# A change to a kernel

A Trainium2 kernel in raw Bass. Each change is traced through the code before it is run; then its result is given, and at the end why.

## The inputs

From the reference program:

~~~python
D_MODEL = 1024
BATCH = 1
SEQ = 1024
DEPTH = 2
HEAD_DIM = 64
N_HEADS = D_MODEL // HEAD_DIM
N_HEADS_A = N_HEADS // 2
N_HEADS_B = N_HEADS - N_HEADS_A
N_HEADS_C = N_HEADS
IDX_HEADS = 16
IDX_DIM = 64
TOPK_MAX = 256
DIL_PATTERNS = ((128, 1), (512, 4), (2048, 16))
Q_BLOCK = 128
D_FF = 2816
CONV_WIDTH = 3
P_DIM = 256
ROPE_THETA = 10000.0
EPS = 1e-6
N_EVEN = (DEPTH + 1) // 2
N_ODD = DEPTH // 2
EVEN_SPLITS = (N_HEADS_A * HEAD_DIM,) * 3 + (N_HEADS_A,) + (N_HEADS_B * HEAD_DIM,) * 3 + (IDX_HEADS * IDX_DIM, IDX_DIM, IDX_HEADS)
WIN_EVEN = int(sum(EVEN_SPLITS))
WIN_ODD = 3 * N_HEADS_C * HEAD_DIM
kernel_name = "fox_dsa_dilated_hybrid_trunk"
_drawn_inputs = setup_inputs
def setup_inputs(seed: int = 0) -> dict:
    key = jax.random.key(seed)
    ks = jax.random.split(key, 24)
    f32 = jnp.float32
    nrm = lambda k, shape, sc: jax.random.normal(k, shape, f32) * sc
    gain = lambda k, shape: 1.0 + 0.05 * jax.random.normal(k, shape, f32)
    return {
        "x": nrm(ks[0], (BATCH, SEQ, D_MODEL), 1.0),
        "p": nrm(ks[1], (DEPTH, BATCH, SEQ, P_DIM), 1.0),
        "norm_mix": gain(ks[2], (DEPTH, D_MODEL)),
        "w_in_even": nrm(ks[3], (N_EVEN, D_MODEL, WIN_EVEN), D_MODEL ** -0.5),
        "b_forget": 3.0 + 0.5 * jax.random.normal(ks[4], (N_EVEN, N_HEADS_A), f32),
        "q_norm_a": gain(ks[5], (N_EVEN, HEAD_DIM)),
        "k_norm_a": gain(ks[6], (N_EVEN, HEAD_DIM)),
        "q_norm_b": gain(ks[7], (N_EVEN, HEAD_DIM)),
        "k_norm_b": gain(ks[8], (N_EVEN, HEAD_DIM)),
        "w_in_odd": nrm(ks[9], (N_ODD, D_MODEL, WIN_ODD), D_MODEL ** -0.5),
        "q_norm_c": gain(ks[10], (N_ODD, HEAD_DIM)),
        "k_norm_c": gain(ks[11], (N_ODD, HEAD_DIM)),
        "w_out": nrm(ks[12], (DEPTH, D_MODEL, D_MODEL), 0.5 * D_MODEL ** -0.5),
        "norm_ffn": gain(ks[13], (DEPTH, D_MODEL)),
        "w_gate": nrm(ks[14], (DEPTH, D_MODEL, D_FF), D_MODEL ** -0.5),
        "w_up": nrm(ks[15], (DEPTH, D_MODEL, D_FF), D_MODEL ** -0.5),
        "conv_w": nrm(ks[16], (DEPTH, CONV_WIDTH, D_FF), CONV_WIDTH ** -0.5),
        "conv_b": nrm(ks[17], (DEPTH, D_FF), 0.02),
        "w_down": nrm(ks[18], (DEPTH, D_FF, D_MODEL), 0.5 * D_FF ** -0.5),
        "norm_ple": gain(ks[19], (DEPTH, D_MODEL)),
        "w_ple_gate": nrm(ks[20], (DEPTH, D_MODEL, D_MODEL), D_MODEL ** -0.5),
        "w_ple_proj": nrm(ks[21], (DEPTH, P_DIM, D_MODEL), 0.5 * P_DIM ** -0.5),
    }
def setup_inputs(seed=0):
    import zlib
    import numpy as np
    out = dict(_drawn_inputs(seed))
    spreads = {}
    factors = {'norm_mix': 4.154,
     'q_norm_a': 8.0,
     'k_norm_a': 8.0,
     'q_norm_b': 8.0,
     'k_norm_b': 8.0,
     'q_norm_c': 8.0,
     'k_norm_c': 8.0,
     'conv_b': 6.852,
     'norm_ple': 8.0}
    for name, (base, spread) in spreads.items():
        noise = np.random.default_rng([zlib.crc32(name.encode()), seed]).standard_normal(out[name].shape)
        drawn = base * np.exp(spread * noise) if base else spread * noise
        out[name] = __import__('jax').numpy.asarray(drawn.astype(out[name].dtype))
    for name, factor in factors.items():
        out[name] = (out[name] * factor).astype(out[name].dtype)
    return out
~~~

## The kernel

This version passes the check below. Parts that the changes do not touch are left out, as marked.

~~~python
from collections import namedtuple
from contextlib import ExitStack
import numpy as np
import concourse.bass as bass
from concourse import mybir
ALU = mybir.AluOpType
ACT = mybir.ActivationFunctionType
AX_X = mybir.AxisListType.X
F32 = mybir.dt.float32
F32R = mybir.dt.float32r
BF16 = mybir.dt.bfloat16
I32 = mybir.dt.int32
# ... lines 13 to 31 left out
TAILW = 88
KB = 1024
MERGED_AT, HI_AT, LO_AT, STRIP_AT = (32 * n * KB for n in range(4))
EXTRA_AT, SMALL_AT = 160 * KB, 172 * KB
INDEX_SRC = [3080, 3592]
HEADS_SRC = [0, 512, 1544, 2056, 1024, 2568]
ODD_VALUES = (4, 5)
def host_tables():
# ... lines 40 to 46 left out
    mult = np.zeros(dist.shape)
# ... lines 48 to 51 left out
    square = np.stack([np.eye(P), np.triu(np.ones((P, P))), np.ones((P, P)), fold]).astype(np.float32)
    bits = np.broadcast_to((1 << np.arange(30, -1, -1)).astype(np.int32), (P, 31))
    seen = (np.arange(P)[:, None] + P * np.arange(TSEL, NT)[None, :] + 1).astype(np.float32)
    return {"c_rope": rope, "c_mask": np.stack([causal, dil]), "c_square": square,
# ... lines 56 to 76 left out
    def sem(self, name):
        self.used.append(self.nc.alloc_semaphore(f"{self.name}_{name}"))
        return self.used[-1]
# ... lines 80 to 86 left out
    def __init__(self, st, xn, junk, gain, at=None):
# ... lines 88 to 90 left out
class Feed:
    def __init__(self, st, src, hi, lo, banks, ident, gain=None, norm=None, slot=lambda t: t, first=0, first_root=None, tag="f_"):
        self.src, self.hi, self.lo, self.banks, self.ident, self.gain, self.slot = src, hi, lo, banks, ident, gain, slot
        self.norm, self.first, self.first_root = norm, first, first if first_root is None else first_root
# ... lines 95 to 99 left out
    def square(self, act, t):
# ... lines 101 to 114 left out
    def scale(self, dve, t):
        n = t - self.first
# ... lines 117 to 124 left out
    def turn(self, pe, t):
        n = t - self.first
# ... lines 127 to 139 left out
    def round(self, act, t):
        for h in range(2):
            act.wait_ge(self.turned, 2 * (t - self.first) + h + 1)
            act.activation(self.hi[self.part(t, h)], self.banks[t % 2][h].rearrange("p (k n) -> p k n", n=P),
                           ACT.Copy).then_inc(self.rounded, 1)
    def rest(self, dve, t):
        for h in range(2):
            dve.wait_ge(self.rounded, 2 * (t - self.first) + h + 1)
            dve.tensor_tensor(self.lo[self.part(t, h)], self.banks[t % 2][h].rearrange("p (k n) -> p k n", n=P),
                              self.hi[self.part(t, h)].bitcast(F32), ALU.subtract).then_inc(self.rested, 1)
    def ready(self, pe, t):
        pe.wait_ge(self.rested, 2 * (t - self.first + 1))
def index_projection_stage(nc, name, x, x_src, square, square_src, gain, hi, lo, strips, tails, proj, at, tail, rope):
    S = len(strips)
# ... lines 154 to 158 left out
    ident = square[:, 0, :]
    with Stage(nc, name) as st:
# ... lines 161 to 183 left out
        def _(sp):
# ... lines 185 to 193 left out
            sp.dma_start(square[:], square_src).then_inc(square_in, 16)
# ... lines 195 to 220 left out
        def _(act):
# ... lines 222 to 224 left out
            def square(t):
                act.wait_ge(x_in[t], 16)
                feed.square(act, t)
            square(0)
            square(1)
# ... lines 230 to 232 left out
            square(2)
# ... lines 234 to 236 left out
            square(3)
            for u in range(NT * S):
                s, t = u // NT, u % NT
                if u == NT + 2:
                    for h in range(2):
                        act.wait_ge(tok_done, h + 1)
                        act.activation(tail[:, 4 * h:4 * h + 4, :], tp[:, 2 + h, 0:4 * TAILW].rearrange("p (t c) -> p t c", c=TAILW),
# ... lines 244 to 246 left out
                if s == 0 and t + 4 < NT:
                    square(t + 4)
# ... lines 249 to 278 left out
        def _(dve):
# ... lines 280 to 314 left out
            key = tail[:, :, KI_AT:KI_AT + HD].rearrange("p t (i d) -> p t i d", i=2)
# ... lines 316 to 380 left out
def projection_stage(nc, name, x, buf, ident, proj, vsplit, stats, next_head=None):
    S = len(buf.strips)
# ... lines 383 to 387 left out
    with Stage(nc, name) as st:
# ... lines 389 to 394 left out
        feed = Feed(st, x, hi, lo, [[tp[:, 2 * i + h, :] for h in range(2)] for i in range(2)], ident, buf.gain, buf.norm,
                    slot=buf.slot, first=AHEAD, first_root=ROOTS)
        n_tab_in, n_raw_in, n_step = (st.sem(n) for n in ("n_tab_in", "n_raw_in", "n_step"))
# ... lines 398 to 405 left out
        def _(sp):
            for b in range(2):
                sp.sem_inc(raw_in[b], 16 * CH // 2)
            for u in range(NT * S):
# ... lines 410 to 415 left out
                if next_head is not None and (s, t) == (S - 1, 1):
# ... lines 417 to 419 left out
                    next_head.load(sp, 0, 0, n_raw_in)
                    next_head.load_tables(sp, n_tab_in)
# ... lines 422 to 432 left out
        def _(act):
# ... lines 434 to 439 left out
            act.sem_inc(hi_ready, CH)
            for u in range(NT * S):
# ... lines 442 to 458 left out
                if s == 0 and t + 4 < NT:
                    feed.square(act, t + 4)
# ... lines 461 to 463 left out
        def _(pool):
# ... lines 465 to 476 left out
            pool.sem_inc(lo_ready, CH)
# ... lines 478 to 485 left out
            if next_head is not None:
                pool.wait_ge(filled, NT * (S - 1))
                pool.wait_ge(rstd_step, 2 * QK + 1)
                next_head.first_scaled(pool, n_raw_in, n_step)
                next_head.first_rotated(pool, n_tab_in, n_step)
# ... lines 491 to 588 left out
def output_stage(nc, name, merged, buf, hi, lo, ident, x, nxt, x_src=None):
    S = 2
# ... lines 591 to 594 left out
    with Stage(nc, name) as st:
# ... lines 596 to 602 left out
        n_raw_in = [st.sem(f"n_raw_in{b}") for b in range(2)]
# ... lines 604 to 607 left out
        def _(sp):
# ... lines 609 to 617 left out
            for b in range(2):
                for dst, src in zip(nxt.raw, nxt.sources):
                    sp.dma_start(dst[:, b, :].rearrange("p (k n) -> p k n", n=P),
                                 src[:, b * P:(b + 1) * P].rearrange("(k p) n -> p k n", p=P)).then_inc(n_raw_in[b], 16)
        @block.scalar
        def _(act):
# ... lines 624 to 627 left out
            def split_next(b):
                act.wait_ge(n_raw_in[b], 32)
# ... lines 630 to 640 left out
            for t in range(AHEAD):
                act.wait_ge(added, NT + t + 1)
                nfeed.square(act, t)
# ... lines 644 to 697 left out
def ple_stage(nc, name, x, buf, ident, nxt=None, final=None):
# ... lines 699 to 705 left out
    with Stage(nc, name) as st:
# ... lines 707 to 709 left out
        feed = Feed(st, x, hi, lo, [[tp[:, 2 * i + h, :] for h in range(2)] for i in range(2)], ident, buf.gain, buf.norm,
                    slot=buf.slot, first=AHEAD, first_root=ROOTS)
        if nxt is not None:
            nfeed = Feed(st, x, nxt.hi, nxt.lo, feed.banks, ident, nxt.gain, nxt.norm, slot=nxt.slot, tag="n_")
            n_raw_in = [st.sem(f"n_raw_in{b}") for b in range(2)]
# ... lines 715 to 723 left out
        def _(sp):
# ... lines 725 to 730 left out
            if nxt is not None:
                sp.wait_ge(lo_ready, CH)
                nxt.load(sp, 0, n_raw_in[0])
                nxt.load(sp, 1, n_raw_in[1])
                sp.wait_ge(feed.scaled, NT - AHEAD)
                nfeed.load(sp)
                for n in range(2, nxt.CH):
                    sp.wait_ge(n_lo_ready, n - 1)
                    nxt.load(sp, n, n_raw_in[n % 2])
# ... lines 740 to 745 left out
        def _(act):
# ... lines 747 to 756 left out
            for t in range(ROOTS, NT):
                feed.square(act, t)
            split(0)
            split(1)
            for i, (s, t) in enumerate(UNITS):
# ... lines 762 to 767 left out
                if nxt is not None and i >= 12:
                    n = i - 12
                    act.wait_ge(n_raw_in[n % 2], 16 * (n // 2 + 1))
                    act.activation(nxt.chunk(0, n)[0], nxt.raw[:, n % 2, :, :], ACT.Copy).then_inc(n_hi_ready, 1)
                if nxt is not None and 8 <= i < 8 + nxt.ROOTS:
                    act.wait_ge(added, i - 3)
                    nfeed.square(act, i - 8)
# ... lines 775 to 909 left out
class Staging:
    def __init__(self, st, proj, q_at, k_at, q_gain, k_gain, rstd, q_grp, k_grp, rope, decay, gains_at):
        self.fox = decay is not None
        self.proj, self.columns, self.rstd, self.groups = proj, (q_at, k_at), rstd, (q_grp, k_grp)
        self.gain_sources, self.rope, self.decay = (q_gain, k_gain), rope, decay
        place = lambda n, shape, at: st.sb(n, [P] + shape, at=at)
        self.stage = [place("stage0", [2, NT, 2, HD], STRIP_AT), place("stage1", [2, NT, 2, HD], STRIP_AT + 32 * KB)]
        self.raw = [place("raw0", [2, NT, HD], STRIP_AT + (8 if self.fox else 16) * KB), place("raw1", [2, NT, HD], STRIP_AT + 40 * KB)]
        self.xn = place("xn", [2, NT, HD], STRIP_AT + (12 if self.fox else 20) * KB)
        self.gains = place("gains", [2, HD], gains_at)
        if self.fox:
# ... lines 921 to 929 left out
    def load_tables(self, sp, arrived):
        for i, g in enumerate(self.gain_sources):
            sp.dma_start(self.gains[:, i, :], g.partition_broadcast(P)).then_inc(arrived, 16)
        if not self.fox:
# ... lines 934 to 940 left out
    def first_gained(self, pool, i, tab_in, step):
# ... lines 942 to 945 left out
        if i == 1:
            pool.tensor_copy(self.col[:, 0, :], self.decay[:, :, 0:1].rearrange("p t o -> p (t o)")).then_inc(step, 1)
# ... lines 948 to 964 left out
def attention_stage(nc, name, head, vsplit, v_at, nh, masks, merged, m_at, ident, fold, causal, mask_load=None, staged=False,
                    next_head=None, next_out=None):
    FOX, decay, rstd = head.fox, head.decay, head.rstd
# ... lines 968 to 982 left out
    with Stage(nc, name) as st:
# ... lines 984 to 1005 left out
        n_tab_in, n_raw_in, n_step = (st.sem(n) for n in ("n_tab_in", "n_raw_in", "n_step"))
# ... lines 1007 to 1036 left out
        def _(sp):
# ... lines 1038 to 1042 left out
            if not staged:
# ... lines 1044 to 1050 left out
            if next_head is not None:
                next_head.load(sp, 0, 0, n_raw_in)
                next_head.load_tables(sp, n_tab_in)
# ... lines 1054 to 1063 left out
            if next_out is not None:
                if not staged:
# ... lines 1066 to 1078 left out
        def _(pool):
# ... lines 1080 to 1082 left out
            if staged:
                pool.sem_inc(raw_in[0], 32)
            else:
                head.first_scaled(pool, raw_in[0], first_scaled)
                pool.wait_ge(first_scaled, 2)
                if FOX:
                    pool.tensor_copy(col[:, 0, :], decay[:, :, 0:1].rearrange("p t o -> p (t o)")).then_inc(first_ready, 1)
                pool.wait_ge(first_ready, 3 if FOX else 2)
            pool.sem_inc(raw_free, 1)
            pool.sem_inc(pool_step, 2)
            def body(h, b, j):
# ... lines 1094 to 1099 left out
                pool.sem_inc(raw_free, 1)
                if j is not None:
                    pool.wait_ge(turned, j * (2 * N) + (N0 + b * N))
                if FOX:
# ... lines 1104 to 1106 left out
                    pool.tensor_copy(col[:, b, :], decay[:, :, bass.ds(h, 1)].rearrange("p t o -> p (t o)")).then_inc(pool_step, 1)
# ... lines 1108 to 1117 left out
                pool.sem_inc(stage_ready, 1)
            if not staged:
# ... lines 1120 to 1124 left out
            if next_head is not None:
                next_head.first_scaled(pool, n_raw_in, n_step)
                pool.wait_ge(turned, (nh - 2) * N + N0)
                next_head.first_rotated(pool, n_tab_in, n_step)
# ... lines 1129 to 1137 left out
        def _(act):
# ... lines 1139 to 1157 left out
            def body(h, b, first, last):
                for n, item in enumerate(ITEMS):
                    if not present(item, last):
                        act.wait_ge(rounded, nth_rounded(h, item) - 1)
                        act.sem_inc(rounded, 1)
# ... lines 1163 to 1168 left out
                    for back, g in order.copies.get(item, ()):
                        if not (back and first):
# ... lines 1171 to 1188 left out
        def _(dve):
# ... lines 1190 to 1208 left out
            def row_max(h, b, g, i):
                t = ROWS[g][i]
                dve.wait_ge(s_done, row_tile(h, g, i) + 1)
                dve.sem_inc(seen, 1)
# ... lines 1213 to 1215 left out
            def body(h, b, first, last):
                for n, item in enumerate(ITEMS):
                    if item[0] == "f":
                        if item[1] == 1 and first:
                            dve.wait_ge(drained, nth_drained(h, item) - 1)
                            dve.sem_inc(drained, 1)
# ... lines 1222 to 1229 left out
                    elif not present(item, last):
                        dve.wait_ge(drained, nth_drained(h, item) - 1)
                        dve.sem_inc(drained, 1)
# ... lines 1233 to 1238 left out
                    for ahead, g, i in order.maxima.get(item, ()):
                        if not (ahead and last):
                            if FOX and i == 0 and (ahead or not first):
# ... lines 1242 to 1246 left out
            if not staged:
# ... lines 1248 to 1280 left out
        def _(pe):
# ... lines 1282 to 1319 left out
            def body(h, b, first, last):
                for n, item in enumerate(ITEMS):
                    missing = item == ("f", 1) and first
                    if missing or not present(item, last):
                        pe.wait_ge(turned, nth(h, item) - 1)
                        pe.sem_inc(turned, 1)
                    else:
# ... lines 1327 to 1330 left out
                        elif not first:
# ... lines 1332 to 1344 left out
                    for ahead, g, i in order.logits.get(item, ()):
                        if not (ahead and last):
                            if i == 0 and (ahead or not first):
                                pe.wait_ge(drained, (h + ahead - 1) * M + (M0 + TURNED_BEFORE[g] + 1))
                            if ahead or not first or EXPS_BEFORE[g][i] > 0:
                                pe.wait_ge(exp_done, (h + ahead) * 8 + EXPS_BEFORE[g][i])
                            logits(h + ahead, 1 - b if ahead else b, g, i)
                    for back, g, k in order.values.get(item, ()):
                        if not (back and first):
                            of, buf = (h - 1, 1 - b) if back else (h, b)
                            if k == 0:
                                if g == 0:
                                    pe.wait_ge(v_in[b], (h - b) * 8 + 16)
                                if not (first and g == 0):
# ... lines 1359 to 1371 left out
            if not staged:
# ... lines 1373 to 1388 left out
SELW = sel_at(NT)
NSEL = NT - TSEL
class FirstStrip:
    def __init__(self, st, w, mask, consts, b_forget):
# ... lines 1393 to 1396 left out
        self.mask = mask
# ... lines 1398 to 1403 left out
    def load_consts(self, sp):
        for dst, src in ((self.mask[:], self.consts["mask"]), (self.bits[:], self.consts["bits"]), (self.seen[:], self.consts["seen"]),
# ... lines 1406 to 1413 left out
def indexer_stage(nc, name, proj, tail, score, ident, first):
    T0 = TSEL
    QW = NSEL * P
    with Stage(nc, name) as st:
# ... lines 1418 to 1441 left out
        def _(sp):
# ... lines 1443 to 1449 left out
            first.load_consts(sp)
            for c in range(4):
                first.load(sp, c)
# ... lines 1453 to 1458 left out
        def _(pool):
            pool.memset(score, 0.0).then_inc(zeroed, 1)
        halves = [(0, 4), (4, NSEL)]
        @block.scalar
        def _(act):
# ... lines 1464 to 1480 left out
            heads(act, body, lambda c: first.split(act, c))
        @block.vector
        def _(dve):
# ... lines 1484 to 1488 left out
            def body(h, b, more):
                for t in range(T0, NT):
                    u = h * NSEL + (t - T0)
                    cols = score[:, sel_at(t):sel_at(t + 1)]
                    dve.wait_ge(relu_done, u + 1)
                    dve.sem_inc(s_free, 1)
# ... lines 1495 to 1498 left out
            dve.sem_inc(acc_done, 2)
# ... lines 1500 to 1503 left out
            dve.tensor_scalar(wi[:], tail[:, :, WI_AT:WI_AT + IDXH], SC, None, ALU.mult).then_inc(zeroed, 1)
            dve.wait_ge(zeroed, 2)
            for n in range(2):
                lo_part(0, 0, n)
            heads(dve, body)
        @block.tensor
        def _(pe):
            def turn(h, b, n):
                lo_t, hi_t = halves[n]
                if n == 0:
                    pe.wait_ge(raw_in[b], (h - b) * 8 + 16)
                pe.wait_ge(lo_done, h * 2 + (1 + n))
                pe.sem_inc(seen, 1)
                for k in range(lo_t, hi_t):
                    mm = pe.transpose(ps_t[0:HD, n, (k - lo_t) * P:(k - lo_t + 1) * P], raw[:, b, k, :], ident)
                mm.then_inc(turned, 1)
            def body(h, b, more):
                pe.wait_ge(lo_done, h * 2 + 4)
                for t in range(T0, NT):
                    u = h * NSEL + (t - T0)
                    pe.wait_ge(s_free, u + 1)
                    for at in range(0, (t + 1) * P, 512):
                        end = min(at + 512, (t + 1) * P)
                        q = q2[:, b, (t - T0) * P:(t - T0 + 1) * P]
                        pe.matmul(ps_s[:, t % 2, at:end], q, kl[:, at:end], start=True, stop=False)
                        mm = pe.matmul(ps_s[:, t % 2, at:end], q, kh[:, at:end], start=False, stop=True)
                    mm.then_inc(s_done, 1)
                    if t - T0 < 2 and more:
                        turn(h + 1, 1 - b, t - T0)
            pe.sem_inc(s_free, 2)
            for n in range(2):
                for k in range(4):
                    mm = pe.transpose(ps_t[0:HD, n, k * P:(k + 1) * P], tail[:, n * 4 + k, KI_AT:KI_AT + HD], ident)
                mm.then_inc(turned, 1)
            for n in range(2):
                turn(0, 0, n)
            pe.wait_ge(dup_in, 32)
            heads(pe, body)
def project_select_stage(nc, name, hi, lo, strips, proj, vsplit, room, stats, score, mask, tail, square, decay, first, next_head=None):
    S = len(strips)
    QK = S - 2
    G = 512 // HD
    NB = 4
    CH = 4
    kc = KD // CH
    NH = 8
    junk, above, eq = (room[:, n * SEQ:(n + 1) * SEQ] for n in range(3))
    hits = room[:, 0:SELW // 2].bitcast(BF16)
    with Stage(nc, name) as st:
        raw = first.raw
        w_hi = [first.w_hi, st.sb("w_hi", [P, KD, 512], F32R)]
        w_lo = [first.w_lo, st.sb("w_lo", [P, KD, 512], F32R)]
        out = st.sb("out", [P, 2, 512])
        vout = st.sb("vout", [P, 2, G, 2, HD], F32R)
        square_out = st.sb("square_out", [P, NB, G, HD])
        half = st.sb("half", [P, NT, G])
        f, a, lf, before = (st.sb(n, [P, NT, NH]) for n in ("f", "a", "lf", "before"))
        bias, bits, seen = first.bias, first.bits, first.seen
        thr, cand, ok = (st.sb(n, [P, NSEL], I32) for n in ("thr", "cand", "ok"))
        cnt, sign, level, want, tmp = (st.sb(n, [P, NSEL]) for n in ("cnt", "sign", "level", "want", "tmp"))
        zeros = st.sb("zeros", [P, 1])
        acc = st.ps("acc", [P, NB, 512])
        ps_d = st.ps("d", [P, NT, NH])
        raw_in, hi_ready, lo_ready, const_in = first.raw_in, first.hi_ready, first.lo_ready, first.const_in
        stored = [st.sem(f"stored{b}") for b in range(2)]
        vstored = [st.sem(f"vstored{b}") for b in range(2)]
        filled, copied, taken, rest_done, rstd_step, half_ready = (
# ... lines 1571 to 1577 stand in the diff
        def strip_loop(engine, body):
            with engine.Fori(0, QK // 2) as i:
                for b in range(2):
                    body(2 * i + b, b)
            for s in range(QK, S):
                body(s, s % 2)
        @block.sync
        def _(sp):
            def load(s, c):
                sp.wait_ge(lo_ready, CH * (s - 1) + c + 1)
                sp.dma_start(raw[:, c, :, :], strips[s][c * kc * P:(c + 1) * kc * P, :]
                             .rearrange("(k p) n -> p k n", p=P)).then_inc(raw_in[c], 16)
            for b in range(2):
                sp.sem_inc(stored[b], 16)
            for s in range(S):
                for t in range(NT):
                    if s + 1 < S and t % 2 == 0:
                        load(s + 1, t // 2)
                    rows = slice(t * P, (t + 1) * P)
                    if next_head is not None and (s, t) == (S - 1, 1):
                        for b in range(2):
                            sp.wait_ge(stored[b], 16 * (NT // 2) * QK + 16)
                        sp.wait_ge(filled, NT * (S - 1))
                        next_head.load(sp, 0, 0, n_raw_in)
                        next_head.load_tables(sp, n_tab_in)
                    if s < QK:
                        sp.wait_ge(copied, NT * s + t + 1)
                        sp.dma_start(proj[rows, s * 512:(s + 1) * 512], out[:, t % 2, :]).then_inc(stored[t % 2], 16)
                    else:
                        sp.wait_ge(rest_done, NT * (s - QK) + t + 1)
                        sp.dma_start(vsplit[rows, (s - QK) * 1024:(s - QK + 1) * 1024],
                                     vout[:, t % 2, :, :, :].bitcast(F32).rearrange("p h i d -> p (h i d)")).then_inc(vstored[t % 2], 16)
            for b in range(2):
                sp.wait_ge(stored[b], 16 * (NT // 2) * QK + 16)
                sp.wait_ge(vstored[b], 16 * (NT // 2) * (S - QK))
        @block.scalar
        def _(act):
            def split(s, b, c):
                act.wait_ge(raw_in[c], s * 16 + 16)
                if not isinstance(s, int) or s >= 2:
                    act.wait_ge(filled, NT * (s - 1) + 1)
                act.activation(w_hi[b][:, c * kc:(c + 1) * kc, :], raw[:, c, :, :], ACT.Copy).then_inc(hi_ready, 1)
            def head_unit(s, t):
                act.wait_ge(filled, NT * s + t + 1)
                act.wait_ge(stored[t % 2], (s * (NT // 2) + (t // 2 + 1)) * 16)
                act.activation(out[:, t % 2, :], acc[:, t % NB, :], ACT.Copy).then_inc(copied, 1)
                for g in range(G):
                    sq = act.activation(square_out[:, t % NB, g, :], acc[:, t % NB, g * HD:(g + 1) * HD], ACT.Square,
                                        accum_out=stats[:, t, bass.ds(s * G + g, 1)])
                sq.then_inc(taken, 1)
            def value_unit(s, t):
                v = NT * (s - QK) + t
                act.wait_ge(filled, NT * s + t + 1)
                if v < 2:
                    act.wait_ge(stored[t % 2], 16 * (NT // 2) * QK + 16)
                else:
                    act.wait_ge(rest_done, v - 1)
                    act.wait_ge(vstored[t % 2], 16 * (v // 2))
                act.activation(out[:, t % 2, :], acc[:, t % NB, :], ACT.Copy).then_inc(copied, 1)
                act.activation(vout[:, t % 2, :, 0, :], acc[:, t % NB, :].rearrange("p (h d) -> p h d", d=HD),
                               ACT.Copy).then_inc(taken, 1)
            def body(s, b):
                for t in range(NT):
                    if t % 2 == 0 and (not isinstance(s, int) or s + 1 < S):
                        split(s + 1, 1 - b, t // 2)
                    if isinstance(s, int) and s >= QK:
                        value_unit(s, t)
                    else:
                        head_unit(s, t)
            act.wait_ge(gate_ready, 1)
            act.activation(a[:], f[:], ACT.Abs).then_inc(log_step, 1)
            act.wait_ge(log_step, 1)
            act.activation(a[:], a[:], ACT.Exp, scale=-1.0).then_inc(log_step, 1)
            act.wait_ge(log_step, 2)
            act.activation(a[:], a[:], ACT.Ln, bias=1.0).then_inc(log_step, 1)
            strip_loop(act, body)
        @block.gpsimd
        def _(pool):
            def low(s, b, c):
                pool.wait_ge(hi_ready, s * CH + (c + 1))
                part = (slice(None), slice(c * kc, (c + 1) * kc), slice(0, 512))
                pool.tensor_tensor(w_lo[b][part], raw[:, c, :, :], w_hi[b][part].bitcast(F32), ALU.subtract).then_inc(lo_ready, 1)
            def rstd(s, t):
                part = stats[:, t:t + 2, s * G:(s + 1) * G]
                pool.wait_ge(taken, s * NT + (t + 2 + NB))
                pool.tensor_scalar(part, part, 1.0 / HD, EPS, ALU.mult, ALU.add).then_inc(rstd_step, 1)
                pool.wait_ge(rstd_step, s * NT + (t + 1))
                pool.tensor_tensor(part, part, half[:, 0:2, :], ALU.pow).then_inc(rstd_step, 1)
            def body(s, b):
                for t in range(NT):
                    if t % 2 == 0 and (not isinstance(s, int) or s + 1 < S):
                        low(s + 1, 1 - b, t // 2)
                    if isinstance(s, int) and s >= QK:
                        pool.wait_ge(taken, NT * s + t + (1 + NB))
                        pool.tensor_tensor(vout[:, t % 2, :, 1, :], out[:, t % 2, :].rearrange("p (h d) -> p h d", d=HD),
                                           vout[:, t % 2, :, 0, :].bitcast(F32), ALU.subtract).then_inc(rest_done, 1)
                    elif t % 2 == 1:
                        rstd(s, t - 1)
                    if next_head is not None and s == S - 1:
                        if t == 2:
                            pool.wait_ge(filled, NT * (S - 1))
                            pool.wait_ge(rstd_step, QK * NT)
                            next_head.first_scaled(pool, n_raw_in, n_step)
# ... lines 1681 to 1687 stand in the diff
                low(0, 0, c)
            pool.wait_ge(half_ready, 1)
            for s in range(S):
                body(s, s % 2)
        @block.vector
        def _(dve):
            n = [0]
            def link(ins):
                ins.then_inc(step, 1)
                n[0] += 1
                dve.wait_ge(step, n[0])
            def tick(ins):
                ins.then_inc(step, 1)
                n[0] += 1
            dve.wait_ge(const_in, 64)
            dve.tensor_tensor(f[:], tail[:, :, F_AT:F_AT + NH], bias[:].to_broadcast([P, NT, NH]), ALU.add).then_inc(gate_ready, 1)
            link(dve.memset(zeros[:], 0.0))
            link(dve.memset(thr[:], 0))
            for t, cols, i in tiles:
                diag = slice(cols.stop - P, cols.stop)
                w = (t + 1) * P
                link(dve.tensor_tensor(score[:, diag], score[:, diag], causal, ALU.add))
                link(dve.tensor_scalar(junk[:, 0:w], score[:, cols], 0.0, 0.0, ALU.is_ge, ALU.add, accum_out=cnt[:, i:i + 1]))
            link(dve.tensor_scalar(tmp[:], cnt[:], float(TOPK), None, ALU.is_ge))
            link(dve.tensor_scalar(sign[:], tmp[:], 2.0, -1.0, ALU.mult, ALU.add))
            link(dve.tensor_scalar(want[:], seen[:], -1.0, float(2 * TOPK - 1), ALU.mult, ALU.add))
            link(dve.tensor_tensor(want[:], want[:], tmp[:], ALU.mult))
            link(dve.scalar_tensor_tensor(want[:], seen[:], float(TOPK - 1), want[:], ALU.subtract, ALU.add))
            for t, cols, i in tiles:
                diag = slice(cols.stop - P, cols.stop)
                link(dve.tensor_scalar(score[:, cols], score[:, cols], sign[:, i:i + 1], None, ALU.mult))
                link(dve.scalar_tensor_tensor(score[:, diag], causal, 4.0, score[:, diag], ALU.mult, ALU.add))
            dve.wait_ge(log_step, 3)
            link(dve.scalar_tensor_tensor(lf[:], f[:], 0.0, a[:], ALU.min, ALU.subtract))
            link(dve.memset(before[:, 0, :], 0.0))
            for t in range(1, NT):
                link(dve.tensor_tensor(before[:, t, :], before[:, t - 1, :], lf[:, t - 1, :], ALU.add))
            dve.sem_inc(sums_ready, 1)
            for k in range(31):
                bit = bits[:, k:k + 1].to_broadcast([P, NSEL])
                link(dve.tensor_tensor(cand[:], thr[:], bit, ALU.bitwise_or))
                for t, cols, i in tiles:
                    tick(dve.tensor_scalar(hits[:, cols], score[:, cols], cand[:, i:i + 1].bitcast(F32), 0.0,
                                           ALU.is_ge, ALU.add, accum_out=cnt[:, i:i + 1]))
                dve.wait_ge(step, n[0])
                link(dve.tensor_tensor(ok[:], cnt[:], want[:], ALU.is_ge))
                link(dve.tensor_tensor(ok[:], ok[:], bit, ALU.mult))
                link(dve.tensor_tensor(thr[:], thr[:], ok[:], ALU.bitwise_or))
# ... lines 1736 to 1741 stand in the diff
                s, at = score[:, cols], level[:, i:i + 1]
                link(dve.tensor_scalar(s, s, sign[:, i:i + 1], None, ALU.mult))
                link(dve.scalar_tensor_tensor(score[:, diag], causal, 8.0, score[:, diag], ALU.mult, ALU.add))
                tick(dve.tensor_scalar(above[:, 0:w], s, at, 0.0, ALU.is_gt, ALU.add, accum_out=cnt[:, i:i + 1]))
                link(dve.tensor_scalar(eq[:, 0:w], s, at, None, ALU.is_equal))
                link(dve.tensor_scalar(tmp[:, i:i + 1], cnt[:, i:i + 1], -1.0, float(TOPK), ALU.mult, ALU.add))
                link(dve.tensor_tensor_scan(junk[:, 0:w], eq[:, 0:w], zeros[:].to_broadcast([P, w]), 0.0, ALU.add, ALU.add))
                link(dve.scalar_tensor_tensor(junk[:, 0:w], junk[:, 0:w], tmp[:, i:i + 1], eq[:, 0:w], ALU.is_le, ALU.mult))
                link(dve.tensor_tensor(above[:, 0:w], above[:, 0:w], junk[:, 0:w], ALU.add))
                link(dve.tensor_scalar(s, above[:, 0:w], 1.0, -NEG, ALU.subtract, ALU.mult))
        @block.tensor
        def _(pe):
            def body(s, b):
                if isinstance(s, int) and s == QK:
                    pe.wait_ge(sums_ready, 1)
                    flat = lambda z: z[:].rearrange("p t h -> p (t h)")
                    pe.matmul(flat(ps_d), square[:, 1, :], flat(lf), start=True, stop=False)
                    pe.matmul(flat(ps_d), square[:, 2, :], flat(before), start=False, stop=True).then_inc(sums_done, 1)
                for t in range(NT):
                    pe.wait_ge(taken, NT * s + (t + 1))
                    for k in range(KD):
                        if t == 0 and k % kc == 0:
                            pe.wait_ge(lo_ready, s * CH + (k // kc + 1))
                        mm = mm3(pe, acc[:, t % NB, :], hi[:, k, t * P:(t + 1) * P], lo[:, k, t * P:(t + 1) * P],
                                 w_hi[b][:, k, :], w_lo[b][:, k, :], k == 0, k == KD - 1)
                    mm.then_inc(filled, 1)
            pe.sem_inc(taken, NB)
            strip_loop(pe, body)
def ffn_stage(nc, name, x, buf, nxt, hi, lo, w_gate, w_up, w_down, conv_w, conv_b, ident):
    NG = NFB // 2
    LAST = NT - 1
    raw, w_hi, w_lo, act_f = buf.raw, buf.w_hi, buf.w_lo, buf.act_f
    with Stage(nc, name) as st:
        g = st.sb("g", [P, SEQ + P], at=EXTRA_AT)
        c = st.sb("c", [P, 2, 512], at=EXTRA_AT + 4608)
        cw = st.sb("cw", [P, 4, 32], at=EXTRA_AT + 8704)
        cw4 = st.sb("cw4", [4 * NFB, P], at=EXTRA_AT + 9216)
        a_hi = st.sb("a_hi", [P, 2, SEQ], F32R, at=STRIP_AT + 48 * KB)
        a_lo = st.sb("a_lo", [P, 2, SEQ], F32R, at=STRIP_AT + 56 * KB)
        ps_gu = st.ps("gu", [P, 2, 2, 512])
        ps_d = st.ps("d", [P, 4, 512])
        feed = Feed(st, x, hi, lo, [[ps_d[:, 2 * i + h, :] for h in range(2)] for i in range(2)], ident, buf.gain, buf.norm, first=LAST)
        nfeed = Feed(st, x, nxt.hi, nxt.lo, [[ps_gu[:, i, h, :] for h in range(2)] for i in range(2)], ident, nxt.gain, nxt.norm,
                     slot=nxt.slot, tag="n_")
        n_raw_in = [st.sem(f"n_raw_in{b}") for b in range(2)]
        n_hi_ready, n_lo_ready, n_p_in = st.sem("n_hi_ready"), st.sem("n_lo_ready"), st.sem("n_p_in")
        cw_in, cw_t, ready = st.sem("cw_in"), st.sem("cw_t"), st.sem("ready")
        raw_in = [[st.sem(f"raw_in_{n}{b}") for b in range(2)] for n in "gud"]
        w_hi_done, w_lo_done = st.sem("w_hi_done"), st.sem("w_lo_done")
        (gu_done, g_in, base_done, conv1, conv_done, gelu_done, prod_done, hi_done, lo_done, unit_free, down_done,
         added) = (st.sem(n) for n in ("gu_done", "g_in", "base_done", "conv1", "conv_done", "gelu_done", "prod_done",
                                       "hi_done", "lo_done", "unit_free", "down_done", "added"))
        block = st.block()
        @block.sync
        def _(sp):
            def load_gu(blk, b):
                for n, w in enumerate((w_gate, w_up)):
                    sp.dma_start(raw[n][:, b, :].rearrange("p (k n) -> p k n", n=P),
                                 w[:, bass.ds(blk * P, P)].rearrange("(k p) n -> p k n", p=P)).then_inc(raw_in[n][b], 16)
            def load_down(blk, b):
                sp.dma_start(raw[2][:, b, :], w_down[bass.ds(blk * P, P), :]).then_inc(raw_in[2][b], 16)
            for n in range(2):
                for b in range(2):
                    sp.sem_inc(raw_in[n][b], 16)
            sp.dma_start(cw4[0:3 * NFB, :], conv_w.rearrange("c (b p) -> (c b) p", p=P)).then_inc(cw_in, 16)
            sp.dma_start(cw4[3 * NFB:4 * NFB, :], conv_b.rearrange("(b p) -> b p", p=P)).then_inc(cw_in, 16)
            sp.wait_ge(feed.turned, 2)
# ... lines 1809 to 1819 left out
            for n in range(nxt.CH):
                if n >= 2:
                    sp.wait_ge(n_lo_ready, n - 1)
                nxt.load(sp, n, n_raw_in[n % 2])
# ... lines 1824 to 1826 left out
        def _(act):
# ... lines 1828 to 1835 left out
            def unit(grp, b, half):
# ... lines 1837 to 1848 left out
                act.sem_inc(unit_free, 1)
# ... lines 1850 to 1863 left out
            act.sem_inc(w_hi_done, 4)
            feed.square(act, LAST)
# ... lines 1866 to 1880 left out
            def square_next(t):
                act.wait_ge(added, 16 * NG - 10 + 2 * t)
                nfeed.square(act, t)
            for n in range(nxt.CH):
                if n == nxt.CH - 1:
                    act.wait_ge(lo_done, 4 * NG)
                act.wait_ge(n_raw_in[n % 2], 16 * (n // 2 + 1))
# ... lines 1888 to 1892 left out
        def _(pool):
# ... lines 1894 to 1897 left out
            pool.sem_inc(w_lo_done, 4)
# ... lines 1899 to 1909 left out
        def _(dve):
# ... lines 1911 to 1958 left out
            dve.sem_inc(conv_done, 1)
# ... lines 1960 to 1971 left out
        def _(pe):
# ... lines 1973 to 1986 left out
                                mm = mm3(pe, ps_gu[:, half, n, :], w_hi[n][:, b, k * P:(k + 1) * P], w_lo[n][:, b, k * P:(k + 1) * P],
                                         hi[:, k, cols], lo[:, k, cols], k == 0, k == KD - 1)
                            if n == 1:
                                mm.then_inc(gu_done, 1)
                            if feeding and b == 0 and half == 0 and n == 0:
                                pe.wait_ge(cw_in, 32)
                                pe.transpose(ps_gu[:, 1, 1, 0:4 * NFB], cw4[:], ident[0:4 * NFB, 0:4 * NFB]).then_inc(cw_t, 1)
                                feed.turn(pe, LAST)
                pe.wait_ge(w_lo_done, grp * 6 + 6)
                for t in range(NT):
                    if t == 0:
                        pe.wait_ge(lo_done, grp * 4 + 3)
                    if t == NT // 2:
                        pe.wait_ge(lo_done, grp * 4 + 4)
                    for n in range(2):
                        m = 2 * t + n
                        pe.wait_ge(added, grp * 16 + (m + 1))
                        for b in range(2):
                            mm = mm3(pe, ps_d[:, m % 4, :], a_hi[:, b, t * P:(t + 1) * P], a_lo[:, b, t * P:(t + 1) * P],
                                     w_hi[2][:, b, n * 512:(n + 1) * 512], w_lo[2][:, b, n * 512:(n + 1) * 512], b == 0, b == 1)
                        mm.then_inc(down_done, 1)
                    if last and 4 <= t < 4 + nxt.AHEAD:
                        nfeed.turn(pe, t - 4)
            pe.sem_inc(unit_free, 2)
            pe.sem_inc(added, 4)
            pe.sem_inc(down_done, 1)
            body(0)
            with pe.Fori(0, NG - 2) as i:
                body(i + 1)
            body(NG - 1, True)
def trunk(nc, a, out):
    proj = nc.dram_tensor("proj", (SEQ, PROJW), F32, kind="Internal").ap()
    vsplit = nc.dram_tensor("vsplit", (SEQ, 2 * D), F32, kind="Internal").ap()
    Stage.used.clear()
    with Stage(nc, "k") as top:
        x = top.sb("x", [P, NT, D])
        square = top.sb("square", [P, 4, P])
        ident = square[:, 0, :]
        fold = square[:, 3, 0:HD]
        stats = top.sb("stats", [P, NT, 32])
        Stage.zone = nc.sbuf_base
        chain_hi = top.sb("hi", [P, KD, SEQ], F32R, at=HI_AT)
        chain_lo = top.sb("lo", [P, KD, SEQ], F32R, at=LO_AT)
        w = a["w_in_odd"][0]
        heads = HeadsBuffers(top, chain_hi, chain_lo, a["norm_mix"][1], [w[:, c:c + 512] for c in range(0, 3072, 512)])
        for layer in range(2):
            L = f"l{layer}"
            even = layer == 0
            with Stage(nc, L + "mix") as mix:
                if even:
                    flat = x[:].rearrange("p t d -> p (t d)")
                    score, room = flat[:, 0:SELW], flat[:, SELW:]
                    mask = mix.sb("mask", [P, 2 * P], at=SMALL_AT - 512)
                    decay = mix.sb("decay", [P, NT, 8], at=SMALL_AT + 512)
                    with Stage(nc, L + "h") as hs:
                        tail = hs.sb("tail", [P, NT, TAILW])
                        hi = hs.sb("hi", [P, KD, SEQ], F32R)
                        lo = hs.sb("lo", [P, KD, SEQ], F32R)
                        w = a["w_in_even"][0]
                        index_projection_stage(nc, L + "qi", x, a["x"][0], square, a["c_square"].rearrange("s p c -> p s c"),
                                               a["norm_mix"][layer], hi, lo, [w[:, c:c + 512] for c in INDEX_SRC],
                                               [(F_AT, w[:, 1536:1544]), (KI_AT, w[:, 4104:4184])], proj, QI, tail, a["c_rope"])
                        recycle(nc)
                        with Stage(nc, L + "w") as ws:
                            first = FirstStrip(ws, w[:, HEADS_SRC[0]:HEADS_SRC[0] + 512], mask,
                                               {"mask": a["c_mask"][0][:, SEQ - 2 * P:SEQ], "bits": a["c_bits"], "seen": a["c_seen"]},
                                               a["b_forget"][0])
                            indexer_stage(nc, L + "idx", proj, tail, score, ident, first)
# ... lines 2055 to 2061 stand in the diff
                recycle(nc)
                merged = mix.sb("merged", [P, NT, D], at=MERGED_AT)
                out_buf = OutBuffers(mix, a["w_out"][layer])
                if even:
                    with Stage(nc, L + "b") as ds:
# ... lines 2067 to 2073 stand in the diff
                else:
                    sliding = mix.sb("sliding", [P, SEQ], at=LO_AT + 20 * KB)
                    masks = [sliding[:, SEQ - (t + 1) * P:SEQ] for t in range(NT)]
                    attention_stage(nc, L + "dil", dil, vsplit, 0, 16, masks, merged, 0, ident, fold, None,
                                    mask_load=(sliding[:], a["c_mask"][1]), staged=True, next_out=out_buf)
                recycle(nc)
            hi, lo = chain_hi, chain_lo
            with Stage(nc, L + "ff") as fs, Stage(nc, L + "pg") as gs:
                ple = PleBuffers(gs, hi, lo, a["norm_ple"][layer], a["w_ple_gate"][layer], a["w_ple_proj"][layer], a["p"][layer, 0])
                buf = FfnBuffers(fs, a["norm_ffn"][layer], a["w_gate"][layer], a["w_up"][layer])
                output_stage(nc, L + "out", merged, out_buf, hi, lo, ident, x, buf, a["x"][0] if even else None)
                recycle(nc)
                ffn_stage(nc, L + "ff", x, buf, ple, hi, lo, a["w_gate"][layer], a["w_up"][layer], a["w_down"][layer],
                          a["conv_w"][layer], a["conv_b"][layer], ident)
            recycle(nc)
            if even:
                ple_stage(nc, L + "pg", x, ple, ident, nxt=heads)
                recycle(nc)
            else:
                ple_stage(nc, L + "pg", x, ple, ident, final=out[0])
NAMES = ["x", "p", "norm_mix", "w_in_even", "b_forget", "q_norm_a", "k_norm_a", "q_norm_b", "k_norm_b",
         "w_in_odd", "q_norm_c", "k_norm_c", "w_out", "norm_ffn", "w_gate", "w_up", "conv_w", "conv_b",
         "w_down", "norm_ple", "w_ple_gate", "w_ple_proj"]
def kernel(**inputs):
    import concourse.bacc as bacc
    from concourse.bass_utils import run_bass_kernel_spmd as run
    nc = bacc.Bacc("TRN2", target_bir_lowering=False, num_devices=1)
    arrays = {f"in_{n}": np.ascontiguousarray(inputs[n]) for n in NAMES}
    arrays.update({f"in_{n}": v for n, v in host_tables().items()})
    aps = {n[3:]: nc.dram_tensor(n, v.shape, mybir.dt.from_np(v.dtype), kind="ExternalInput").ap() for n, v in arrays.items()}
    out = nc.dram_tensor("out", (1, SEQ, D), F32, kind="ExternalOutput").ap()
    trunk(nc, aps, out)
    r = run(nc, [arrays], core_ids=[0])
    return r.results[0]["out"]
~~~

## The check

Each version is built for the chip and then run in the instruction-level simulator with its race detector on. The run must end, and the outputs must be finite and agree with the reference within bounds. A version can fail by a data race, a semaphore race, a deadlock, NaN or inf, wrong values, a read of memory that it has not written, or a refusal by the build. The simulator fills memory that was never written with NaN and refuses most reads of bytes that still belong to an earlier tile.

## Change 1, to the kernel above

~~~diff
--- before.py
+++ after.py
@@ -1571,7 +1571,7 @@
             st.sem(n) for n in ("filled", "copied", "taken", "rest_done", "rstd_step", "half_ready"))
         gate_ready, log_step, sums_ready, sums_done, step = (
             st.sem(n) for n in ("gate_ready", "log_step", "sums_ready", "sums_done", "step"))
-        n_tab_in, n_raw_in, n_step = (st.sem(n) for n in ("n_tab_in", "n_raw_in", "n_step"))
+        n_tab_in, n_raw_in, n_step, decay_ready = (st.sem(n) for n in ("n_tab_in", "n_raw_in", "n_step", "decay_ready"))
         block = st.block()
         tiles = [(t, slice(sel_at(t), sel_at(t + 1)), t - TSEL) for t in range(TSEL, NT)]
         causal = mask[:, P:2 * P]
@@ -1681,7 +1681,7 @@
                         if t == 4:
                             next_head.first_gained(pool, 0, n_tab_in, n_step)
                         if t == 6:
-                            pool.wait_ge(sums_done, 1)
+                            pool.wait_ge(decay_ready, 1)
                             next_head.first_gained(pool, 1, n_tab_in, n_step)
             pool.memset(half[:], -0.5).then_inc(half_ready, 1)
             for c in range(CH):
@@ -1736,6 +1736,7 @@
             dve.wait_ge(sums_done, 1)
             tick(dve.tensor_scalar(decay[:], ps_d[:], -1.0 / SCALE, None, ALU.mult))
             link(dve.tensor_tensor(level[:], sign[:], thr[:].bitcast(F32), ALU.mult))
+            dve.sem_inc(decay_ready, 1)
             for t, cols, i in tiles:
                 w = (t + 1) * P
                 diag = slice(cols.stop - P, cols.stop)
@@ -2055,7 +2056,7 @@
                             fox = Staging(mix, proj, QA, KA, a["q_norm_a"][0], a["k_norm_a"][0], stats, QA // HD, KA // HD, None, decay,
                                           EXTRA_AT + 9 * KB)
                             project_select_stage(nc, L + "in", hi, lo, [w[:, c:c + 512] for c in HEADS_SRC], proj, vsplit, room, stats,
-                                                 score, mask, tail, square, decay, first)
+                                                 score, mask, tail, square, decay, first, fox)
                 else:
                     dil = Staging(mix, proj, 0, 1024, a["q_norm_c"][0], a["k_norm_c"][0], stats, 0, 16, a["c_rope"], None, SMALL_AT + 352)
                     projection_stage(nc, L + "in", x, heads, ident, proj, vsplit, stats, dil)
@@ -2067,7 +2068,7 @@
                         dsa = Staging(ds, proj, QB, KB_, a["q_norm_b"][0], a["k_norm_b"][0], stats, QB // HD, KB_ // HD, a["c_rope"], None,
                                       EXTRA_AT + 10 * KB)
                         attention_stage(nc, L + "foxa", fox, vsplit, 0, 8, None, merged, 0, ident, fold, mask[:, P:2 * P],
-                                        next_head=dsa)
+                                        staged=True, next_head=dsa)
                         masks = [mask[:, 2 * P - (t + 1) * P:2 * P] for t in range(TSEL)]
                         masks += [score[:, sel_at(t):sel_at(t + 1)] for t in range(TSEL, NT)]
                         attention_stage(nc, L + "dsa", dsa, vsplit, D, 8, masks, merged, 512, ident, fold, None, staged=True, next_out=out_buf)
~~~

### Trace

1. Hunk by hunk:
   - Hunk 1 adds semaphore `decay_ready` to `project_select_stage`.
   - Hunk 2 makes the Pool wait at strip 5, t == 6 use `decay_ready` instead of `sums_done`.
   - Hunk 3 adds a Vector `sem_inc(decay_ready, 1)` after the `level` link.
   - Hunk 4 passes `fox` as `next_head`, which turns on SP loads into `raw0` and `gains`, and Pool writes to `xn`, `stage0` and `col`.
   - Hunk 5 sets `staged=True` for `foxa`, so its own first loads and first staging are skipped.

2. Is `decay` written before Pool copies it? Vector runs `tick(... decay[:] ...)`, then `link(... level[:] ...)`, which waits `step >= n[0]`, counting both increments. `dve.sem_inc(decay_ready, 1)` follows that wait, so it is no early sequencer increment. Pool waits 1 and then issues `first_gained(pool, 1, ...)`, which reads `decay[:, :, 0:1]`. The old `sums_done` wait covered only PSUM; the new one covers the SBUF write. Closed.

3. Can that wait hang? Vector needs `const_in` 64, `log_step` 3 and `sums_done` 1. PE posts `sums_done` at s = 4 after `sums_ready`, which Vector posts before its 31 passes. Pool stops only at s = 5, t = 6, after its `rest_done` for that tile. Nothing Vector needs lies beyond it. No cycle.

4. Does the SP load read finished `proj` rows? At (5, 1) it waits `stored[b] >= 16*4*4+16 = 272`. Start is 16; each parity gets 4 stores per strip over 4 strips, 256 more. The total is exactly 272, so all Q/K rows have landed.

5. Where do the new bytes lie, relative to the zone? `stage0` is 96 to 104 KiB, `raw0` 104 to 108, `xn` 108 to 112. If the bump starts at the zone, tail, hi and lo end at 2816 + 65536 = 68352; the first strip's w_hi, w_lo and raw take 48 KiB, to 117504. The new buffers thus sit in first-strip memory, whatever its inner order. Strip 5 has b = 1 and uses the other weight pair, above 117504. `stage1` and `raw1` (128 to 140 KiB) overlap that pair, but only buffer 0 is loaded here.

6. Are the b = 0 weights dead? `filled >= 40` means PE ended strip 4, the last with b = 0. Is `first.raw` dead too? `filled` 40 requires only `taken` 40, that is 36 units, through (4, 3), while `split(5, ..., 3)` comes at (4, 6). That alone is insufficient. But SP earlier waits `rest_done` 8 at (4, 7) and 9 at (5, 0). Pool posts those after `low(5, 1, 3)` at (4, 6); each Q7 core takes instructions in order, and the Trainium skill's GPSIMD page says completion needs all eight cores. `low` itself waited for `hi_ready`, so both raw readers are finished. Closed.

7. `gains` starts at 169 KiB = 173056. Adding the pair (32768), out 4096, vout 8192, square_out 8192, half 256, four gate arrays 1024 and about 500 bytes of small tensors to 117504 gives about 172530. That is below 173056, with about 500 bytes spare, and below mask at 175616. The constructor's exact sizes are left out, as is the address of `col`.

8. Is `stats` ready for `first_scaled`? Each Q/K strip gives 4 calls times 2, so `rstd_step` reaches 32 = `QK * NT`, which Pool awaits at (5, 2). It also waits `filled` 40, and receives `n_raw_in`. SP reached its load after `rest_done` 9, before t = 2, with no wait on a later Pool event. No cycle there.

9. Does `staged=True` leave anything unwritten in `foxa`? The unstaged Pool path scales, gains twice and copies `col` (`first_ready` 3). The new path makes `first_scaled`, `first_gained` 0 and 1, and the i == 1 call includes the same `col` copy. Fox needs no rotation. The staged branch posts `raw_in[0]` 32, with `raw_free` and `pool_step` common to both paths. The remaining `if not staged` bodies are left out, so nothing is concluded from them.

10. Does `dsa` prefetch in `foxa` hit live Fox bytes? `dsa.raw0` is 112 to 116 KiB and `dsa.xn` 116 to 120, above Fox `xn`; gains are 1 KiB apart. Its `stage0` write keeps the wait `turned >= (nh - 2) * N + N0`.

11. The riskiest access is the prefetch into first-strip memory, closed by `filled` 40 together with the `rest_done` waits. The `decay` read is closed by `decay_ready`. Remaining doubt is in left-out staging lines and the thin space margin. The forecast is a pass.

Verdict before the run: it passes the check (chance of passing: 79 in 100).

### Result

The version passed the check. It also gave the right result on a Trainium2 chip.

## Why change 1 passed

A near version failed with a data race:

~~~text
RaceCondition: Single-core race (core 0)
READ(l0mix_decay_63) without proper synchronization with prior op WRITE(l0mix_decay_63) which is DVE instruction #593, but this READ is only synchronized with DVE instructions through #282.
Prior Instruction I-3912 : DVE TensorScalarPtr wait:S[l0in_sums_done]>=1 out=[dt.float32@l0mix_decay_63_set:[[64, 128], [1, 64]]] in=[dt.float32@l0in_d_set:[[64, 128], [1, 64]], -8] op0=AluOpType.mult reverse0=False op1=AluOpType.bypass reverse1=False apply_transpose=False is_tensor_scalar_addr=False is_scalar_tensor_tensor=False is_tensor_tensor_scan=False negate_second_output=False  update:S[l0in_step]++1
[cut]
~~~

From that version to this one:

~~~diff
--- before.py
+++ after.py
@@ -1572,5 +1572,5 @@
         gate_ready, log_step, sums_ready, sums_done, step = (
             st.sem(n) for n in ("gate_ready", "log_step", "sums_ready", "sums_done", "step"))
-        n_tab_in, n_raw_in, n_step = (st.sem(n) for n in ("n_tab_in", "n_raw_in", "n_step"))
+        n_tab_in, n_raw_in, n_step, decay_ready = (st.sem(n) for n in ("n_tab_in", "n_raw_in", "n_step", "decay_ready"))
         block = st.block()
         tiles = [(t, slice(sel_at(t), sel_at(t + 1)), t - TSEL) for t in range(TSEL, NT)]
@@ -1682,5 +1682,5 @@
                             next_head.first_gained(pool, 0, n_tab_in, n_step)
                         if t == 6:
-                            pool.wait_ge(sums_done, 1)
+                            pool.wait_ge(decay_ready, 1)
                             next_head.first_gained(pool, 1, n_tab_in, n_step)
             pool.memset(half[:], -0.5).then_inc(half_ready, 1)
@@ -1737,4 +1737,5 @@
             tick(dve.tensor_scalar(decay[:], ps_d[:], -1.0 / SCALE, None, ALU.mult))
             link(dve.tensor_tensor(level[:], sign[:], thr[:].bitcast(F32), ALU.mult))
+            dve.sem_inc(decay_ready, 1)
             for t, cols, i in tiles:
                 w = (t + 1) * P
~~~

The weakest place is Pool's early copy `self.col[:, 0, :], self.decay[:, :, 0:1]`, now run inside `project_select_stage`. Vector writes `decay` through `tick`, then runs `link` on `level`. That `link` waits on `step` for a count that includes both increments, so the following `dve.sem_inc(decay_ready, 1)` comes after the write has completed. Pool's `pool.wait_ge(decay_ready, 1)` therefore orders its read.

The near version waited on `sums_done` instead. PE posts that when `ps_d` is ready, and the message shows the Vector write itself has `wait:S[l0in_sums_done]>=1`. One increment thus released both the writer (DVE instruction #593) and the reader, whose ordering reached DVE only through #282. That point is likely the `sums_ready` increment, on which PE waits before its sums. The three differing hunks replace exactly this wait.

The deciding rule comes from the code and the message: an increment that releases the writer does not show that its write is done.

The other risk, prefetching over first-strip memory, is held by `sp.wait_ge(filled, NT * (S - 1))`, which is 40, together with the earlier `rest_done` waits, and the `stored` waits of 272 cover the `proj` rows.

The trace in hindsight. The forecast was right. Step 2 decided it: it separated the old wait, good for `ps_d`, from the new one, good for `decay`, and showed that `link` counts both increments. One detail of step 9 is false: the printed unstaged Pool branch scales with `head.first_scaled` and copies `col`, but it issues no gain. That branch posts `first_ready` only once, for `col`, and then waits for 3, so the other two increments are posted outside it, in lines that are left out. The conclusion of step 9 does not depend on which engine applied the gains, since the new path calls `first_gained` for both. The other steps hold, within the doubts named below. The recounts agree: `stored` 16 + 256 = 272, `filled` 40, `taken` 40 as 36 units, `rstd_step` 4 × 8 = 32, and 68352 + 49152 = 117504. Steps 5 and 7 assumed that allocation starts at the zone and left the constructors' exact sizes and the address of `col` open. Step 9 rested partly on left-out lines for the contents of `first_gained` and the other `if not staged` bodies. The simulator pass settles these doubts for the simulator, and the chip run gave the right result.

To carry over. When work that reads a buffer is moved earlier onto another engine, check that its wait is for an increment posted after the buffer's writer completes, and not for the same increment that lets the writer start.
